# A change to a kernel

A Trainium2 kernel in raw Bass. Each change is traced through the code before it is run; then its result is given, and at the end why.

## The inputs

From the reference program:

~~~python
D_MODEL = 1024
BATCH = 1
SEQ = 1024
DEPTH = 1
HEAD_DIM = 64
H_GROUP = D_MODEL // 128
W_GROUP = H_GROUP * HEAD_DIM
N_GROUPS = 3
D_MIX = N_GROUPS * W_GROUP
D_IN = N_GROUPS * 4 * W_GROUP + H_GROUP
CHUNK = 64
N_LEFT_CHUNKS = 8
BAND = (N_LEFT_CHUNKS + 1) * CHUNK
REL_CLIP = 128
Q_BLOCK = 128
EPS = 1e-6
kernel_name = "hymba_style_sb_chunk_fox_hybrid"
_drawn_inputs = setup_inputs
def setup_inputs(seed: int = 0) -> dict:
    key = jax.random.key(seed)
    ks = jax.random.split(key, 10)
    f32 = jnp.float32
    x = jax.random.normal(ks[0], (BATCH, SEQ, D_MODEL), f32)
    norm_g = 1.0 + 0.02 * jax.random.normal(ks[1], (DEPTH, D_MODEL), f32)
    w_in = jax.random.normal(ks[2], (DEPTH, D_MODEL, D_IN), f32) * D_MODEL ** -0.5
    b_forget = 3.0 + 0.5 * jax.random.normal(ks[3], (DEPTH, H_GROUP), f32)
    q_norm_ch = 1.0 + 0.02 * jax.random.normal(ks[4], (DEPTH, HEAD_DIM), f32)
    k_norm_ch = 1.0 + 0.02 * jax.random.normal(ks[5], (DEPTH, HEAD_DIM), f32)
    q_norm_fox = 1.0 + 0.02 * jax.random.normal(ks[6], (DEPTH, HEAD_DIM), f32)
    k_norm_fox = 1.0 + 0.02 * jax.random.normal(ks[7], (DEPTH, HEAD_DIM), f32)
    rel_bias = 0.5 * jax.random.normal(ks[8], (DEPTH, H_GROUP, 2 * REL_CLIP + 1), f32)
    w_out = jax.random.normal(ks[9], (DEPTH, D_MIX, D_MODEL), f32) * D_MIX ** -0.5
    return {"x": x, "norm_g": norm_g, "w_in": w_in, "b_forget": b_forget,
            "q_norm_ch": q_norm_ch, "k_norm_ch": k_norm_ch,
            "q_norm_fox": q_norm_fox, "k_norm_fox": k_norm_fox,
            "rel_bias": rel_bias, "w_out": w_out}
def setup_inputs(seed=0):
    import zlib
    import numpy as np
    out = dict(_drawn_inputs(seed))
    spreads = {}
    factors = {'norm_g': 6.671,
     'q_norm_ch': 8.0,
     'k_norm_ch': 8.0,
     'q_norm_fox': 8.0,
     'k_norm_fox': 8.0,
     'rel_bias': 3.834}
    for name, (base, spread) in spreads.items():
        noise = np.random.default_rng([zlib.crc32(name.encode()), seed]).standard_normal(out[name].shape)
        drawn = base * np.exp(spread * noise) if base else spread * noise
        out[name] = __import__('jax').numpy.asarray(drawn.astype(out[name].dtype))
    for name, factor in factors.items():
        out[name] = (out[name] * factor).astype(out[name].dtype)
    return out
~~~

## The kernel

This version passes the check below. Parts that the changes do not touch are left out, as marked.

~~~python
from contextlib import ExitStack
import numpy as np
import concourse.bass as bass
from concourse import mybir
F32 = mybir.dt.float32
F32R = mybir.dt.float32r
ALU = mybir.AluOpType
ACT = mybir.ActivationFunctionType
AX = mybir.AxisListType
P = 128
SEQ = 1024
DM = 1024
HD = 64
HG = 8
WG = HG * HD
NGROUP = 3
DMIX = NGROUP * WG
RELW = 257
CHUNK = 64
WIN = 5
EPS = 1e-6
BIG_NEG = -1e30
KT = DM // P
TT = SEQ // P
MT = DMIX // P
PAIRS = NGROUP * HG // 2
PPG = HG // 2
NB = PAIRS * 2 * TT
HALF = 512
RING = 3
REVW = P * WIN + P
def group(n):
    return n // (2 * TT * PPG)
def slot(n):
    return (n // TT) % 2
# ... lines 36 to 38 left out
def score_parts(n):
    k0, nb = window(n)
    w = nb * P
    if w <= HALF:
        return 0, [(0, k0 * P, max(w, 256))]
    off = 256 if w == 640 else 0
    return off, [(off, k0 * P, HALF - off), (HALF, k0 * P + HALF - off, w + off - HALF)]
def chunks(n):
    nb = window(n)[1]
    return [(c, min(4, nb - c)) for c in range(0, nb, 4)]
CHUNK0 = [0]
for _n in range(NB):
# ... lines 51 to 93 stand in the diff
        return 1
    if step[0] == "mixed":
        return MT // 4
    return 0
TURN0, HI0 = {}, {}
_t = _h = 0
for _s in PLAN:
# ... lines 101 to 106 stand in the diff
    return PAIRS * KT + 2 * step[2]
def build(nc, x, norm_g, w_in, b_forget, q_norm_ch, k_norm_ch, q_norm_fox, k_norm_fox, rel_bias, w_out, out):
    decay_d = nc.dram_tensor("decay_scratch", (HG, SEQ), F32).ap()
    rev_d = nc.dram_tensor("bias_scratch", (HG, REVW), F32).ap()
    skew_d = nc.dram_tensor("skew_scratch", (HG, P, REVW), F32).ap()
    mix_d = nc.dram_tensor("mixed_scratch", (SEQ, DMIX), F32).ap()
    with ExitStack() as ctx:
        def sb(name, shape, dt=F32):
            return ctx.enter_context(nc.sbuf_tensor(name, shape, dt))
        def sem(name):
            return ctx.enter_context(nc.semaphore(name))
        big = sb("big", [P, 2 * MT * DM], F32R)
# ... lines 119 to 124 left out
        raw = sb("raw", [P, TT, HALF])
        stack = sb("stack", [P, 2, 3, SEQ], F32R)
        vst = sb("vst", [P, 2, TT, P], F32R)
        qks = sb("qks", [P, 2, TT, 2, HD])
        gate = sb("gate", [P, 2, TT, HD])
        zbuf = sb("zbuf", [P, 2, SEQ])
        rbuf = sb("rbuf", [P, 2, SEQ + 1])
        bias = sb("bias", [P, 2, SEQ])
        pt = sb("pt", [P, RING, 4, 2, P], F32R)
        mo = sb("mo", [P, 2, TT, HD])
        ident = sb("ident", [P, P])
# ... lines 136 to 141 left out
        gain = sb("gain", [P, NGROUP])
        small = sb("small", [P, 4, 4])
        xs = sb("xs", [P, 2, 2])
        ms = sb("ms", [P, 32])
        rs = sb("rs", [P, 32])
        mhalf = sb("mhalf", [P, 32])
        bf = sb("bf", [HG, 1])
        psS = ctx.enter_context(nc.psum_tensor("psS", [P, 2, 2 * HALF], F32))
        psT = ctx.enter_context(nc.psum_tensor("psT", [P, 2, HALF], F32))
        psO = ctx.enter_context(nc.psum_tensor("psO", [P, HALF], F32))
        psP = ctx.enter_context(nc.psum_tensor("psP", [P, HALF], F32))
        mixin = raw[:, :, :].rearrange("p a b -> p (a b)")
# ... lines 154 to 160 left out
        s_rs = sem("s_rs")
        s_xn = sem("s_xn")
        s_wld = [sem(f"s_wld{i}") for i in range(3)]
        s_whi = sem("s_whi")
        s_wlo = sem("s_wlo")
        s_turn = sem("s_turn")
# ... lines 167 to 172 stand in the diff
        s_ss = sem("s_ss")
        s_qn = sem("s_qn")
        s_vhi = sem("s_vhi")
        s_vlo = sem("s_vlo")
        s_ge = sem("s_ge")
        s_gr = sem("s_gr")
        s_gate = sem("s_gate")
        s_scores = sem("s_scores")
        s_sig = sem("s_sig")
        s_rem = sem("s_rem")
        s_w = sem("s_w")
        s_z = sem("s_z")
        s_nm = sem("s_nm")
        s_exp = sem("s_exp")
        s_pv = sem("s_pv")
# ... lines 188 to 194 stand in the diff
        s_fd = sem("s_fd")
        s_fa = sem("s_fa")
        s_sp = sem("s_sp")
        s_wf = sem("s_wf")
        s_scr = sem("s_scr")
# ... lines 200 to 206 stand in the diff
        s_xr = [sem("s_xr0"), sem("s_xr1")]
        wf_raw = mo[:, 0, 0, :].rearrange("p (k c) -> p k c", k=KT)
        wf_hl = [pt[:, 0, i, 0, 0:KT * HG].rearrange("p (k c) -> p k c", k=KT) for i in range(2)]
        f_rows = [bias[0:HG, 0, :], bias[0:HG, 1, :], rbuf[0:HG, 0, 0:SEQ], rbuf[0:HG, 1, 0:SEQ]]
        rel_row = wraw[0:HG, 0, 0:RELW]
# ... lines 212 to 219 stand in the diff
        def last_turn(step):
            return TURN0[step] + turns_of(step)
        def bias_loads(n):
            return n // (2 * TT) - PPG + 1
        block = ctx.enter_context(nc.Block())
        @block.sync
        def _(sp):
            with nc.allow_non_contiguous_dma(reason="a few thousand single elements, once"):
                sp.dma_start(gx[:, :], norm_g[0].rearrange("(k p) -> p k", p=P)).then_inc(s_gain, 16)
                for t in range(2):
                    sp.dma_start(zbuf[:, t, :], x[0, t * P:(t + 1) * P, :]).then_inc(s_x[t], 16)
                for t, (q, k) in enumerate(((q_norm_ch, k_norm_ch), (q_norm_fox, k_norm_fox))):
                    sp.dma_start(gain[0:HD, t + 1:t + 2], q.rearrange("a d -> d a")).then_inc(s_gain, 16)
                    sp.dma_start(gain[HD:P, t + 1:t + 2], k.rearrange("a d -> d a")).then_inc(s_gain, 16)
# ... lines 234 to 239 stand in the diff
                    g, jj = divmod(j, PPG)
                    src = w_in[0, k * P:(k + 1) * P, g * 4 * WG:(g + 1) * 4 * WG].rearrange(
                        "p (f c) -> p f c", f=4)[:, :, jj * P:(jj + 1) * P]
                    dst = wraw[:, c % 3, :].rearrange("p (f c) -> p f c", f=4)
                elif c < PAIRS * KT + 2 * MT:
                    k, i = divmod(c - PAIRS * KT, 2)
                    src = w_out[0, k * P:(k + 1) * P, i * HALF:(i + 1) * HALF]
# ... lines 247 to 249 left out
                if c == 0:
                    sp.wait_ge(s_revd, 2)
# ... lines 252 to 254 left out
            for step in PLAN:
                if step[0] == "x" and step[1] + 2 < TT:
                    t = step[1] + 2
                    sp.wait_ge(s_turn, 2 * (t - 1))
                    sp.dma_start(zbuf[:, t % 2, :], x[0, t * P:(t + 1) * P, :]).then_inc(s_x[t % 2], 16)
                if step[0] == "x" and step[1] == TT - 1:
                    sp.wait_ge(s_revd, 2)
                    sp.dma_start(rev_d, rev_row).then_inc(s_scr, 16)
                    for c in range(3):
                        load_weights(c)
                if step[0] == "forget":
                    sp.wait_ge(s_scr, 16)
                    for h in range(HG):
                        sp.dma_start(skew_d[h], rev_d[h:h + 1, :].broadcast_to([P, REVW])).then_inc(s_skew, 16)
                    sp.wait_ge(s_fd, 4)
                    sp.dma_start(decay_d, f_rows[0]).then_inc(s_scr, 16)
# ... lines 271 to 278 stand in the diff
                    if j > PPG:
                        sp.wait_ge(s_z, nslot((j - 1) * 2 * TT + (s + 1) * TT)[1])
                    head = 2 * (j % PPG) + s
                    if j // PPG == 1:
                        src = bass.AP(skew_d[head].tensor, head * P * REVW + P - 1, [[REVW - 1, P], [1, P * WIN]])
                        sp.dma_start(bias[:, s, 0:P * WIN], src).then_inc(s_bias[s], 16)
# ... lines 285 to 312 stand in the diff
            nc.gpsimd.memset(foldm[:, :], 0.0).then_inc(s_const, 1)
            nc.gpsimd.memset(bias[:, 0, 0:386], 0.0).then_inc(s_const, 1)
            nc.gpsimd.memset(mhalf[:, :], -0.5).then_inc(s_const, 1)
            nc.gpsimd.memset(rbuf[:, :, SEQ:SEQ + 1], 1.0).then_inc(s_const, 1)
            pool.wait_ge(s_const, 5)
            nc.gpsimd.affine_select(out=ident[:, :], in_=ident[:, :], compare_op=ALU.not_equal, fill=1.0,
                                    base=0, pattern=[[-1, P]], channel_multiplier=1).then_inc(s_const, 1)
            nc.gpsimd.affine_select(out=foldm[:, :], in_=foldm[:, :], compare_op=ALU.not_equal, fill=1.0,
                                    base=0, pattern=[[-1, HD]], channel_multiplier=1).then_inc(s_const, 1)
# ... lines 322 to 324 left out
            nc.gpsimd.affine_select(out=foldm[:, :], in_=foldm[:, :], compare_op=ALU.not_equal, fill=1.0,
                                    base=-HD, pattern=[[-1, HD]], channel_multiplier=1).then_inc(s_const, 1)
            for step in PLAN:
                if step[0] == "x":
                    t = step[1]
                    pool.wait_ge(s_ms, t + 1)
# ... lines 331 to 354 stand in the diff
            nc.scalar.activation(identr[:, :], ident[:, :], ACT.Copy).then_inc(s_const, 1)
            nc.scalar.activation(mask[:, :], bias[:, 0, 0:386], ACT.Copy).then_inc(s_const, 1)
            act.wait_ge(s_gain, 6 * 16)
            act.wait_ge(s_fd, 1)
            for step in PLAN:
                kind = step[0]
                if kind == "x":
# ... lines 362 to 367 left out
                    for u in range(2):
                        m = TURN0[step] + u
                        act.wait_ge(s_turn, m + 1)
                        for i in range(4):
                            k = 4 * u + i
                            ins = nc.scalar.activation(hT[0][:, k, t * P:(t + 1) * P], psT[:, m % 2, i * P:(i + 1) * P],
                                                       ACT.Copy, scale=gx[:, k:k + 1])
                        ins.then_inc(s_hi, 1)
                if kind == "forget":
                    act.wait_ge(s_wf, 16)
                    nc.scalar.activation(wf_hl[0], wf_raw, ACT.Copy).then_inc(s_fa, 1)
# ... lines 379 to 381 left out
                    nc.scalar.activation(f_rows[2], f_rows[2], ACT.Exp, scale=-1.0).then_inc(s_fa, 1)
                    act.wait_ge(s_fa, 3)
                    nc.scalar.activation(f_rows[3], f_rows[2], ACT.Ln, bias=1.0).then_inc(s_fa, 1)
                if kind in ("weights", "wout"):
                    for i in range(1 if kind == "weights" else 2):
                        c = wchunk(step) + i
# ... lines 388 to 453 stand in the diff
                    w = window(n)[1] * P
                    src = psS[:, n % 2, off:off + w]
                    q = n % 4
                    if group(n) == 0:
                        if n >= 2:
                            act.wait_ge(s_turn, last_turn(("turn", n - 2)))
                        act.wait_ge(s_scores, n + 1)
                        nc.scalar.activation(zbuf[:, n % 2, 0:w], src, ACT.Sigmoid)
                        nc.scalar.activation(rbuf[:, n % 2, 0:w], src, ACT.Sigmoid, scale=-1.0).then_inc(s_sig, 1)
# ... lines 463 to 495 left out
        def _(dve):
# ... lines 497 to 505 left out
            for step in PLAN:
                kind = step[0]
                if kind == "x":
# ... lines 509 to 515 left out
                    for u in range(2):
                        m = TURN0[step] + u
                        dve.wait_ge(s_hi, HI0[step] + u + 1)
                        for i in range(4):
                            k = 4 * u + i
                            ins = nc.vector.scalar_tensor_tensor(
# ... lines 522 to 525 left out
                if kind == "forget":
# ... lines 527 to 535 left out
                    nc.vector.tensor_tensor_scan(out=f_rows[0], data0=f_rows[2], data1=f_rows[2], initial=0.0,
                                                 op0=ALU.add, op1=ALU.bypass).then_inc(s_fd, 1)
                if kind in ("weights", "wout"):
                    for i in range(1 if kind == "weights" else 2):
                        c = wchunk(step) + i
                        if kind == "weights":
                            hi, lo = (by_head(w[:, step[2], :]) for w in wpair)
                            src = wraw[:, c % 3, :].rearrange("p (f h c) -> p f h c", f=4, h=2)
                        else:
                            hi, lo = (w[:, step[2], i * HALF:(i + 1) * HALF] for w in wo)
                            src = wraw[:, c % 3, :]
# ... lines 547 to 598 stand in the diff
                    w = window(n)[1] * P
                    q = n % 4
                    if group(n) == 0:
                        dve.wait_ge(s_sig, n + 1)
                        rem = rbuf[:, n % 2, 0:w]
                        nc.vector.memset(rbuf[:, n % 2, w:w + 1], 1.0).then_inc(s_rem, 1)
                        back = rem[:, ::-1]
                        nc.vector.tensor_tensor_scan(out=back, data0=back, data1=back, initial=1.0,
                                                     op0=ALU.mult, op1=ALU.bypass).then_inc(s_rem, 1)
                        dve.wait_ge(s_rem, 2 * n + 2)
                        nc.vector.tensor_tensor(zbuf[:, n % 2, 0:w], zbuf[:, n % 2, 0:w],
                                                rbuf[:, n % 2, 1:w + 1], ALU.mult).then_inc(s_w, 1)
                    else:
# ... lines 612 to 620 left out
                        add = bias[:, slot(n), 0:w] if group(n) == 2 else bias[:, slot(n), P * WIN - w:P * WIN]
# ... lines 622 to 633 left out
                if kind == "turn":
                    n = step[1]
                    for u, (c, nb) in enumerate(chunks(n)):
                        m = TURN0[step] + u
                        ci = CHUNK0[n] + u
                        dve.wait_ge(s_hi, HI0[step] + u + 1)
                        nc.vector.tensor_tensor(pt[:, ci % RING, 0:nb, 1, :],
                                                psT[:, m % 2, 0:nb * P].rearrange("p (b q) -> p b q", b=nb),
                                                pt[:, ci % RING, 0:nb, 0, :].bitcast(F32),
                                                ALU.subtract).then_inc(s_evac, 1)
                if kind == "fold":
                    n = step[1]
# ... lines 646 to 655 stand in the diff
                        nc.vector.reciprocal(small[:, n % 4, 3:4], small[:, n % 4, 2:3]).then_inc(s_rd, 1)
                        dve.wait_ge(s_rd, i + 1)
                    dve.wait_ge(s_turn, m + 1)
                    src = psT[:, m % 2, 0:HD]
                    if group(n):
                        nc.vector.scalar_tensor_tensor(out=mo[:, s, b, :], in0=src, scalar=small[:, n % 4, 3:4],
                                                       in1=gate[:, s, b, :], op0=ALU.mult,
                                                       op1=ALU.mult).then_inc(s_evac, 1)
                    else:
                        nc.vector.tensor_tensor(mo[:, s, b, :], src, gate[:, s, b, :], ALU.mult).then_inc(s_evac, 1)
                if kind == "mixed":
                    t = step[1]
                    for u in range(MT // 4):
                        m = TURN0[step] + u
                        dve.wait_ge(s_hi, HI0[step] + u + 1)
                        nc.vector.tensor_tensor(mixT[t % 2][1][:, u * HALF:(u + 1) * HALF], psT[:, m % 2, :],
                                                mixT[t % 2][0][:, u * HALF:(u + 1) * HALF].bitcast(F32),
                                                ALU.subtract).then_inc(s_evac, 1)
                if kind == "out":
# ... lines 675 to 681 stand in the diff
            pe.wait_ge(s_const, 11)
            for step in PLAN:
                kind = step[0]
                if kind == "x":
                    t = step[1]
                    pe.wait_ge(s_xn, t + 1)
                    for u in range(2):
                        m = TURN0[step] + u
                        if m >= 2:
                            pe.wait_ge(s_evac, m - 1)
                        for i in range(4):
                            ins = nc.tensor.transpose(psT[:, m % 2, i * P:(i + 1) * P],
                                                      zbuf[:, t % 2, (4 * u + i) * P:(4 * u + i + 1) * P], ident[:, :])
                        ins.then_inc(s_turn, 1)
                if kind == "forget":
                    pe.wait_ge(s_fd, 2)
                    pe.wait_ge(s_evac, 2 * TT)
                    for u in range(2):
                        for i, (a, b) in enumerate(((0, 0), (0, 1), (1, 0))):
                            for k in range(KT):
                                ins = nc.tensor.matmul(psS[0:HG, 0, u * HALF:(u + 1) * HALF], wf_hl[a][:, k, :],
                                                       hT[b][:, k, u * HALF:(u + 1) * HALF],
# ... lines 704 to 742 stand in the diff
                            pe.wait_ge(s_z, bc)
                        else:
                            pe.wait_ge(s_sig, a)
                    qs = stack[:, s, 0, b * P:(b + 1) * P]
                    off, parts = score_parts(n)
                    for pi, (col, key, w) in enumerate(parts):
                        dst = psS[:, n % 2, col:col + w]
                        last = pi == len(parts) - 1
                        masked = group(n) != 1 and last
                        nc.tensor.matmul(dst, qs, stack[:, s, 1, key:key + w], start=True, stop=False)
                        ins = nc.tensor.matmul(dst, qs, stack[:, s, 2, key:key + w], start=False, stop=not masked)
                        if masked:
                            end = off + P * (b + 1) if b else 256
                            m0 = (1 if b else 1 + P) - (group(n) == 2)
                            ins = nc.tensor.matmul(psS[:, n % 2, end - 256:end], identr[:, :], mask[:, m0:m0 + 256],
                                                   start=False, stop=True)
                    ins.then_inc(s_scores, 1)
                if kind == "values":
# ... lines 761 to 768 stand in the diff
                        ci = CHUNK0[n] + u
                        pe.wait_ge(s_evac, TURN0[("turn", n)] + u + 1)
                        for i in range(nb):
                            ins = nc.tensor.matmul(psO[:, 0:2 * P], vst[:, s, k0 + c + i, :],
                                                   pt[:, ci % RING, i, :, :], start=(c + i == 0),
                                                   stop=(c + i == total - 1))
                        ins.then_inc(s_pv, 1)
                if kind == "turn":
# ... lines 777 to 782 left out
                    for u, (c, nb) in enumerate(chunks(n)):
                        m = TURN0[step] + u
                        pe.wait_ge(s_evac, m - 1)
                        for i in range(nb):
                            ins = nc.tensor.transpose(psT[:, m % 2, i * P:(i + 1) * P],
# ... lines 788 to 796 left out
                if kind == "mixed":
                    t = step[1]
                    pe.wait_ge(s_mx[t % 2], 16 * (t // 2 + 1))
                    for u in range(MT // 4):
                        m = TURN0[step] + u
                        pe.wait_ge(s_evac, m - 1)
                        for i in range(4):
                            c = (t % 2) * DMIX + (4 * u + i) * P
                            ins = nc.tensor.transpose(psT[:, m % 2, i * P:(i + 1) * P], mixin[:, c:c + P], ident[:, :])
# ... lines 806 to 823 left out
def kernel(**inputs):
# ... lines 825 to 830 left out
    for name in _INS:
        a = _np.ascontiguousarray(inputs[name])
        arrays[f"in_{name}_dram"] = a
        args.append(nc.dram_tensor(f"in_{name}_dram", a.shape, _mybir.dt.from_np(a.dtype), kind="ExternalInput").ap())
    args.append(nc.dram_tensor("out_0_dram", (1, SEQ, DM), _mybir.dt.float32, kind="ExternalOutput").ap())
# ... lines 836 to 838 left out
~~~

## The check

Each version is built for the chip and then run in the instruction-level simulator with its race detector on. The run must end, and the outputs must be finite and agree with the reference within bounds. A version can fail by a data race, a semaphore race, a deadlock, NaN or inf, wrong values, a read of memory that it has not written, or a refusal by the build. The simulator fills memory that was never written with NaN and refuses most reads of bytes that still belong to an earlier tile.

## Change 1, to the kernel above

~~~diff
--- before.py
+++ after.py
@@ -51,43 +51,63 @@
     CHUNK0.append(CHUNK0[-1] + len(chunks(_n)))
 def plan():
     steps = [("x", t) for t in range(TT)] + [("forget", 0)]
-    steps += [("weights", 0, k) for k in range(KT)] + [("project", 0, t) for t in range(TT)]
-    steps += [("heads", 0, 0)]
+    steps += [("weights", 0, k) for k in range(KT)]
+    for t in range(TT):
+        steps += [("project", 0, t, 0, KT), ("raw", 0, t)]
     steps += [("weights", 1, k) for k in range(KT)]
+    steps += [("heads", 0, 0, 0)]
     for n in range(NB + 3):
         j, r = divmod(n, 2 * TT)
+        parts = []
+        if n < NB and j + 1 < PAIRS:
+            at, end = UNIT0[r], UNIT0[r + 1]
+            while at < end:
+                t, k = divmod(at, KT)
+                k1 = min(KT, k + end - at)
+                parts.append([("project", j + 1, t, k, k1)] + ([("raw", j + 1, t)] if k1 == KT else []))
+                at += k1 - k
         if n < NB:
             steps.append(("scores", n))
+        if n >= 3:
+            steps.append(("fold", n - 3))
         if 2 <= n < NB + 2:
             steps.append(("values", n - 2))
+        if parts:
+            steps += parts[0]
         if 1 <= n < NB + 1:
             steps.append(("turn", n - 1))
-        if n >= 3:
-            steps.append(("fold", n - 3))
+        for p in parts[1:]:
+            steps += p
         if n >= NB:
             continue
-        if r == 2:
-            steps.append(("heads", j, 1))
-        if 3 <= r < 3 + TT and j + 1 < PAIRS:
-            steps.append(("project", j + 1, r - 3))
-        if r == 11 and j + 1 < PAIRS and (j + 1) // PPG > 0:
-            steps.append(("stats", j + 1))
-        if r == 12 and j + 1 < PAIRS:
-            steps.append(("heads", j + 1, 0))
-        if r >= 12 and j + 2 < PAIRS:
-            steps += [("weights", j + 2, k) for k in (2 * (r - 12), 2 * (r - 12) + 1)]
-        if 3 <= r < 3 + MT and j + 1 == PAIRS:
-            steps += [("wout", 0, r - 3)]
+        if r == 1:
+            steps += [("heads", j, 0, 1), ("heads", j, 1, 0)]
+        if r == 3:
+            steps.append(("heads", j, 1, 1))
+        if j + 1 < PAIRS:
+            if r in (9, 15) and j + 1 >= PPG:
+                steps.append(("stats", j + 1, r // 15))
+            if r == 11:
+                steps.append(("heads", j + 1, 0, 0))
+        if r in (14, 15) and j + 2 < PAIRS:
+            steps += [("weights", j + 2, k) for k in range(4 * (r - 14), 4 * (r - 13))]
+        if r < MT and j + 1 == PAIRS:
+            steps += [("wout", 0, r)]
     steps.append(("mixed", 0))
     for t in range(TT):
         if t + 1 < TT:
             steps.append(("mixed", t + 1))
         steps.append(("out", t))
     return steps
+UNITS = [0, 6, 5, 5, 4, 4, 3, 3, 7, 6, 5, 5, 4, 4, 3, 0]
+UNIT0 = [sum(UNITS[:r]) for r in range(2 * TT + 1)]
+assert UNIT0[-1] == KT * TT
 PLAN = plan()
 def turns_of(step):
-    if step[0] in ("x", "heads"):
+    if step[0] == "x":
         return 2
+    if step[0] == "heads":
+        return 1
     if step[0] == "turn":
         return len(chunks(step[1]))
     if step[0] == "fold":
@@ -101,6 +121,8 @@
     TURN0[_s], HI0[_s] = _t, _h
     _t += turns_of(_s)
     _h += turns_of(_s) if _s[0] != "fold" else 0
+HEADS = {s: i for i, s in enumerate(s for s in PLAN if s[0] == "heads")}
+HEADS_A = sum(s[1] < PPG for s in HEADS)
 def wchunk(step):
     if step[0] == "weights":
         return step[1] * KT + step[2]
@@ -167,6 +189,7 @@
         s_hi = sem("s_hi")
         s_evac = sem("s_evac")
         s_proj = sem("s_proj")
+        s_wk = sem("s_wk")
         s_raw = sem("s_raw")
         s_sq = sem("s_sq")
         s_sum = sem("s_sum")
@@ -188,7 +211,7 @@
         s_oc = sem("s_oc")
         s_os = sem("s_os")
         s_rd = sem("s_rd")
-        s_mo = [sem("s_mo0"), sem("s_mo1")]
+        s_mo = [sem(f"s_mo{i}") for i in range(4)]
         s_bias = [sem("s_bias0"), sem("s_bias1")]
         s_corner = sem("s_corner")
         s_f = sem("s_f")
@@ -200,7 +223,7 @@
         s_skew = sem("s_skew")
         s_rev = sem("s_rev")
         s_revd = sem("s_revd")
-        s_out = sem("s_out")
+        s_out = [sem("s_out0"), sem("s_out1")]
         s_mx = [sem("s_mx0"), sem("s_mx1")]
         s_oacc = sem("s_oacc")
         s_res = sem("s_res")
@@ -212,8 +235,8 @@
         rev_row = raw[0:HG, 0:2, :].rearrange("p a b -> p (a b)")[:, 0:REVW]
         def by_head(w):
             return w.rearrange("p (h f c) -> p f h c", h=2, f=4)
-        def part(f, s):
-            return raw[:, :, (4 * s + f) * HD:(4 * s + f + 1) * HD]
+        def part(f, s, u):
+            return raw[:, 4 * u:4 * u + 4, (4 * s + f) * HD:(4 * s + f + 1) * HD]
         def nslot(n):
             a = 2 * TT * PPG
             return min(n, a), max(0, n - a)
@@ -234,6 +257,19 @@
                 sp.dma_start(bf[:, :], b_forget.rearrange("a h -> h a")).then_inc(s_gain, 16)
             sp.dma_start(wf_raw, w_in[0, :, NGROUP * 4 * WG:].rearrange("(k p) c -> p k c", p=P)).then_inc(s_wf, 16)
             sp.dma_start(rel_row, rel_bias[0]).then_inc(s_rev, 16)
+            def load_mixed(t):
+                if t % 4 == 0:
+                    sp.wait_ge(s_mo[t // 2], 16 * PAIRS)
+                    sp.wait_ge(s_mo[t // 2 + 1], 16 * PAIRS)
+                if t >= 2:
+                    sp.wait_ge(s_turn, last_turn(("mixed", t - 2)))
+                sp.dma_start(mixin[:, (t % 2) * DMIX:(t % 2 + 1) * DMIX],
+                             mix_d[t * P:(t + 1) * P, :]).then_inc(s_mx[t % 2], 16)
+                if t < 2:
+                    sp.wait_ge(s_turn, last_turn(("turn", NB - 2 + t)))
+                else:
+                    sp.wait_ge(s_res, t - 1)
+                sp.dma_start(zbuf[:, t % 2, :], x[0, t * P:(t + 1) * P, :]).then_inc(s_xr[t % 2], 16)
             def load_weights(c):
                 if c < PAIRS * KT:
                     j, k = divmod(c, KT)
@@ -271,8 +307,8 @@
                 if step[0] in ("weights", "wout"):
                     for i in range(1 if step[0] == "weights" else 2):
                         load_weights(wchunk(step) + i + 3)
-                if step[0] == "heads" and step[1] >= PPG:
-                    _, j, s = step
+                if step[0] == "heads" and step[1] >= PPG and step[3] == 0:
+                    _, j, s, _ = step
                     if j == PPG and s == 0:
                         sp.wait_ge(s_skew, 16 * HG)
                         sp.wait_ge(s_scr, 32)
@@ -285,28 +321,23 @@
                     else:
                         sp.dma_start(bias[:, s, :], decay_d[head:head + 1, :].broadcast_to([P, SEQ])
                                      ).then_inc(s_bias[s], 16)
-                if step[0] == "fold" and step[1] % TT == TT - 1:
-                    n = step[1]
-                    h = n // TT
+                if step[0] == "fold" and step[1] % 4 == 3:
+                    n = step[1]
+                    h, u = n // TT, n % TT // 4
                     sp.wait_ge(s_evac, last_turn(step))
-                    sp.dma_start(mix_d[:, h * HD:(h + 1) * HD].rearrange("(t p) c -> p t c", p=P),
-                                 mo[:, slot(n), :, :]).then_inc(s_mo[slot(n)], 16)
-                if step[0] == "mixed":
-                    t = step[1]
-                    if t == 0:
-                        sp.wait_ge(s_mo[0], 16 * PAIRS)
-                        sp.wait_ge(s_mo[1], 16 * PAIRS)
-                    if t >= 2:
-                        sp.wait_ge(s_turn, last_turn(("mixed", t - 2)))
-                        sp.wait_ge(s_out, 16 * (t - 1))
-                    sp.dma_start(mixin[:, (t % 2) * DMIX:(t % 2 + 1) * DMIX],
-                                 mix_d[t * P:(t + 1) * P, :]).then_inc(s_mx[t % 2], 16)
-                    sp.dma_start(zbuf[:, t % 2, :], x[0, t * P:(t + 1) * P, :]).then_inc(s_xr[t % 2], 16)
+                    sp.dma_start(mix_d[u * HALF:(u + 1) * HALF, h * HD:(h + 1) * HD].rearrange("(t p) c -> p t c", p=P),
+                                 mo[:, slot(n), 4 * u:4 * u + 4, :]).then_inc(s_mo[2 * u + slot(n)], 16)
+                    if n == NB - 5:
+                        for t in range(2):
+                            load_mixed(t)
                 if step[0] == "out":
                     t = step[1]
+                    if t + 2 < TT:
+                        load_mixed(t + 2)
                     sp.wait_ge(s_res, t + 1)
-                    sp.dma_start(out[0, t * P:(t + 1) * P, :], zbuf[:, t % 2, :]).then_inc(s_out, 16)
-            sp.wait_ge(s_out, 16 * TT)
+                    sp.dma_start(out[0, t * P:(t + 1) * P, :], rbuf[:, t % 2, 0:SEQ]).then_inc(s_out[t % 2], 16)
+            for o in s_out:
+                sp.wait_ge(o, 16 * (TT // 2))
         @block.gpsimd
         def _(pool):
             nc.gpsimd.memset(ident[:, :], 0.0).then_inc(s_const, 1)
@@ -331,24 +362,26 @@
                     nc.gpsimd.tensor_tensor(xs[:, t % 2, 1:2], xs[:, t % 2, 0:1], mhalf[:, 0:1],
                                             ALU.pow).then_inc(s_rs, 1)
                 if step[0] == "stats":
-                    pool.wait_ge(s_ss, 2 * (step[1] - PPG + 1))
-                    nc.gpsimd.tensor_tensor(rs[:, :], ms[:, :], mhalf[:, :], ALU.pow).then_inc(s_rs, 1)
+                    _, j, u = step
+                    pool.wait_ge(s_ss, 2 * (j - PPG) + u + 1)
+                    nc.gpsimd.tensor_tensor(rs[:, 16 * u:16 * u + 16], ms[:, 16 * u:16 * u + 16], mhalf[:, 0:16],
+                                            ALU.pow).then_inc(s_rs, 1)
                 if step[0] == "heads":
-                    _, j, s = step
-                    h = 2 * j + s
-                    if j < PPG:
-                        pool.wait_ge(s_ge, h + 1)
-                    else:
-                        pool.wait_ge(s_gr, 2 * (h - 2 * PPG) + 2)
-                    nc.gpsimd.tensor_tensor(gate[:, s, :, :], gate[:, s, :, :],
-                                            part(3, s), ALU.mult).then_inc(s_gate, 1)
-                    if j // PPG == 1:
+                    _, j, s, u = step
+                    i = HEADS[step]
+                    pool.wait_ge(s_ge, i + 1)
+                    if j >= PPG:
+                        pool.wait_ge(s_gr, 2 * (i - HEADS_A) + 2)
+                    nc.gpsimd.tensor_tensor(gate[:, s, 4 * u:4 * u + 4, :], gate[:, s, 4 * u:4 * u + 4, :],
+                                            part(3, s, u), ALU.mult).then_inc(s_gate, 1)
+                    if j // PPG == 1 and u == 0:
                         jj = j - PPG
                         pool.wait_ge(s_bias[s], 16 * (jj + 1))
-                        pool.wait_ge(s_gate, h + 1)
+                        pool.wait_ge(s_gate, i + 1)
                         nc.gpsimd.memset(bias[0:CHUNK, s, P * WIN - CHUNK:P * WIN], BIG_NEG).then_inc(s_corner, 1)
-                        pool.wait_ge(s_corner, 2 * (h - 2 * PPG) + 1)
+                        pool.wait_ge(s_corner, 2 * (2 * jj + s) + 1)
                         nc.gpsimd.memset(bias[CHUNK:P, s, 0:CHUNK], BIG_NEG).then_inc(s_corner, 1)
+                        pool.wait_ge(s_corner, 2 * (2 * jj + s) + 2)
         @block.scalar
         def _(act):
             act.wait_ge(s_const, 9)
@@ -388,66 +421,66 @@
                         if kind == "weights":
                             dst = by_head(wpair[0][:, step[2], :])
                             src = wraw[:, c % 3, :].rearrange("p (f h c) -> p f h c", f=4, h=2)
-                            if step[1] and step[2] == 0:
-                                act.wait_ge(s_proj, TT * step[1])
+                            if step[1]:
+                                act.wait_ge(s_wk, KT * (step[1] - 1) + step[2] + 1)
                         else:
                             dst = wo[0][:, step[2], i * HALF:(i + 1) * HALF]
                             src = wraw[:, c % 3, :]
                             if step[2] == 0:
-                                act.wait_ge(s_proj, TT * PAIRS)
+                                act.wait_ge(s_wk, KT * PAIRS)
                         act.wait_ge(s_wld[c % 3], 16 * (c // 3 + 1))
                         nc.scalar.activation(dst, src, ACT.Copy).then_inc(s_whi, 1)
-                if kind == "project":
+                if kind == "raw":
                     _, j, t = step
                     i = j * TT + t
-                    act.wait_ge(s_proj, i + 1)
-                    if t == 0 and j:
-                        act.wait_ge(s_vlo, 2 * j)
-                        act.wait_ge(s_gate, 2 * j)
+                    if t < TT - 1:
+                        act.wait_ge(s_proj, j * (TT - 1) + t + 1)
+                    else:
+                        act.wait_ge(s_wk, KT * (j + 1))
+                    if t % 4 == 0 and j:
+                        used = HEADS[("heads", j - 1, 1, t // 4)]
+                        act.wait_ge(s_vlo, used + 1)
+                        act.wait_ge(s_gate, used + 1)
                         if j <= PPG:
-                            act.wait_ge(s_turn, last_turn(("heads", j - 1, 1)))
+                            act.wait_ge(s_turn, last_turn(("heads", j - 1, 1, t // 4)))
                         else:
-                            act.wait_ge(s_qn, 2 * (j - PPG))
+                            act.wait_ge(s_qn, used - HEADS_A + 1)
                     if i == 0:
                         act.wait_ge(s_scr, 16)
                     nc.scalar.activation(raw[:, t, :], psP[:, :], ACT.Copy).then_inc(s_raw, 1)
                 if kind == "stats":
-                    j = step[1]
-                    act.wait_ge(s_raw, TT * (j + 1))
-                    for s in range(2):
-                        if j > PPG:
-                            act.wait_ge(s_turn, last_turn(("heads", j - 1, s)))
-                        nc.scalar.activation(qks[:, s, :, :, :].rearrange("p t f c -> p t (f c)"),
-                                             raw[:, :, 2 * s * P:2 * s * P + P], ACT.Square).then_inc(s_sq, 1)
+                    _, j, u = step
+                    if j > PPG:
+                        act.wait_ge(s_turn, last_turn(("heads", j - 1, 1, u)))
+                    nc.scalar.activation(qks[:, :, 4 * u:4 * u + 4, :, :].rearrange("p s t f c -> p t s (f c)"),
+                                         raw[:, 4 * u:4 * u + 4, :].rearrange("p t (s c) -> p t s c", s=2)[:, :, :, 0:P],
+                                         ACT.Square).then_inc(s_sq, 1)
                 if kind == "heads":
-                    _, j, s = step
-                    h = 2 * j + s
+                    _, j, s, u = step
                     g = j // PPG
-                    if j == 0:
-                        act.wait_ge(s_raw, TT)
-                    for u in range(2):
-                        m = TURN0[step] + u
-                        cols = slice(u * HALF, (u + 1) * HALF)
-                        if u == 0 and j:
-                            act.wait_ge(s_scores, (j - 1) * 2 * TT + (s + 1) * TT)
-                        act.wait_ge(s_turn, m + 1)
-                        nc.scalar.activation(stack[0:HD, s, 0, cols], psT[0:HD, m % 2, :], ACT.Copy,
-                                             scale=gain[0:HD, g:g + 1])
-                        nc.scalar.activation(stack[0:HD, s, 1, cols], psT[HD:P, m % 2, :], ACT.Copy,
-                                             scale=gain[HD:P, g:g + 1])
-                        nc.scalar.activation(stack[HD:P, s, 2, cols], psT[HD:P, m % 2, :], ACT.Copy,
-                                             scale=gain[HD:P, g:g + 1]).then_inc(s_hi, 1)
+                    m = TURN0[step]
+                    cols = slice(u * HALF, (u + 1) * HALF)
+                    last = (j - 1) * 2 * TT + (s + 1) * TT
                     if j:
-                        act.wait_ge(s_pv, CHUNK0[(j - 1) * 2 * TT + (s + 1) * TT])
-                    nc.scalar.activation(vst[:, s, :, 0:HD], part(2, s),
-                                         ACT.Copy).then_inc(s_vhi, 1)
+                        act.wait_ge(s_scores, last)
+                    act.wait_ge(s_turn, m + 1)
+                    nc.scalar.activation(stack[0:HD, s, 0, cols], psT[0:HD, m % 2, :], ACT.Copy,
+                                         scale=gain[0:HD, g:g + 1])
+                    nc.scalar.activation(stack[0:HD, s, 1, cols], psT[HD:P, m % 2, :], ACT.Copy,
+                                         scale=gain[HD:P, g:g + 1])
+                    nc.scalar.activation(stack[HD:P, s, 2, cols], psT[HD:P, m % 2, :], ACT.Copy,
+                                         scale=gain[HD:P, g:g + 1]).then_inc(s_hi, 1)
                     if j:
-                        act.wait_ge(s_evac, last_turn(("fold", (j - 1) * 2 * TT + (s + 1) * TT - 1)))
-                    graw = part(3, s)
+                        act.wait_ge(s_pv, CHUNK0[last])
+                    nc.scalar.activation(vst[:, s, 4 * u:4 * u + 4, 0:HD], part(2, s, u), ACT.Copy).then_inc(s_vhi, 1)
+                    if j:
+                        act.wait_ge(s_evac, last_turn(("fold", last - TT + 4 * u + 3)))
                     if g == 0:
-                        nc.scalar.activation(gate[:, s, :, :], graw, ACT.Sigmoid).then_inc(s_ge, 1)
+                        nc.scalar.activation(gate[:, s, 4 * u:4 * u + 4, :], part(3, s, u),
+                                             ACT.Sigmoid).then_inc(s_ge, 1)
                     else:
-                        nc.scalar.activation(gate[:, s, :, :], graw, ACT.Exp, scale=-1.0).then_inc(s_ge, 1)
+                        nc.scalar.activation(gate[:, s, 4 * u:4 * u + 4, :], part(3, s, u), ACT.Exp,
+                                             scale=-1.0).then_inc(s_ge, 1)
                 if kind == "scores":
                     n = step[1]
                     off, _ = score_parts(n)
@@ -547,52 +580,49 @@
                         dve.wait_ge(s_whi, c + 1)
                         nc.vector.tensor_tensor(lo, src, hi.bitcast(F32), ALU.subtract).then_inc(s_wlo, 1)
                 if kind == "stats":
-                    j = step[1]
+                    _, j, u = step
+                    i = 2 * (j - PPG) + u
+                    half = ms[:, 16 * u:16 * u + 16]
+                    dve.wait_ge(s_sq, i + 1)
                     for s in range(2):
-                        i = 2 * (j - PPG) + s
-                        dve.wait_ge(s_sq, i + 1)
-                        nc.vector.tensor_reduce(ms[:, 16 * s:16 * s + 16],
-                                                qks[:, s, :, :, :].rearrange("p t f c -> p (t f) c"), AX.X,
-                                                ALU.add).then_inc(s_sum, 1)
-                        dve.wait_ge(s_sum, i + 1)
-                        nc.vector.tensor_scalar(ms[:, 16 * s:16 * s + 16], ms[:, 16 * s:16 * s + 16], 1.0 / HD, EPS,
-                                                ALU.mult, ALU.add).then_inc(s_ss, 1)
+                        ins = nc.vector.tensor_reduce(half[:, 8 * s:8 * s + 8], qks[:, s, 4 * u:4 * u + 4, :, :].rearrange(
+                            "p t f c -> p (t f) c"), AX.X, ALU.add)
+                    ins.then_inc(s_sum, 1)
+                    dve.wait_ge(s_sum, i + 1)
+                    nc.vector.tensor_scalar(half, half, 1.0 / HD, EPS, ALU.mult, ALU.add).then_inc(s_ss, 1)
                 if kind == "heads":
-                    _, j, s = step
-                    h = 2 * j + s
+                    _, j, s, u = step
                     g = j // PPG
+                    i = HEADS[step]
+                    m = TURN0[step]
+                    cols = slice(u * HALF, (u + 1) * HALF)
                     if g:
-                        dve.wait_ge(s_rs, TT + j - PPG + 1)
+                        dve.wait_ge(s_rs, TT + 2 * (j - PPG) + u + 1)
+                        r = rs[:, 16 * u + 8 * s:16 * u + 8 * s + 8].rearrange("p (t f) -> p t f", f=2)
                         for f in range(2):
-                            r = rs[:, 16 * s:16 * s + 16].rearrange("p (t f) -> p t f", f=2)[:, :, f:f + 1]
-                            ins = nc.vector.tensor_tensor(
-                                qks[:, s, :, f, :], part(f, s),
-                                r.broadcast_to([P, TT, HD]), ALU.mult)
+                            ins = nc.vector.tensor_tensor(qks[:, s, 4 * u:4 * u + 4, f, :], part(f, s, u),
+                                                          r[:, :, f:f + 1].broadcast_to([P, TT // 2, HD]), ALU.mult)
                         ins.then_inc(s_qn, 1)
-                    for u in range(2):
-                        m = TURN0[step] + u
-                        cols = slice(u * HALF, (u + 1) * HALF)
-                        dve.wait_ge(s_hi, HI0[step] + u + 1)
-                        nc.vector.scalar_tensor_tensor(
-                            out=stack[HD:P, s, 0, cols], in0=psT[0:HD, m % 2, :], scalar=gain[0:HD, g:g + 1],
-                            in1=stack[0:HD, s, 0, cols].bitcast(F32), op0=ALU.mult, op1=ALU.subtract)
-                        nc.vector.scalar_tensor_tensor(
-                            out=stack[HD:P, s, 1, cols], in0=psT[HD:P, m % 2, :], scalar=gain[HD:P, g:g + 1],
-                            in1=stack[HD:P, s, 2, cols].bitcast(F32), op0=ALU.mult, op1=ALU.subtract)
-                        nc.vector.scalar_tensor_tensor(
-                            out=stack[0:HD, s, 2, cols], in0=psT[HD:P, m % 2, :], scalar=gain[HD:P, g:g + 1],
-                            in1=stack[HD:P, s, 2, cols].bitcast(F32), op0=ALU.mult, op1=ALU.subtract
-                        ).then_inc(s_evac, 1)
-                    dve.wait_ge(s_vhi, h + 1)
-                    nc.vector.tensor_tensor(vst[:, s, :, HD:P], part(2, s),
-                                            vst[:, s, :, 0:HD].bitcast(F32), ALU.subtract).then_inc(s_vlo, 1)
+                    dve.wait_ge(s_hi, HI0[step] + 1)
+                    nc.vector.scalar_tensor_tensor(
+                        out=stack[HD:P, s, 0, cols], in0=psT[0:HD, m % 2, :], scalar=gain[0:HD, g:g + 1],
+                        in1=stack[0:HD, s, 0, cols].bitcast(F32), op0=ALU.mult, op1=ALU.subtract)
+                    nc.vector.scalar_tensor_tensor(
+                        out=stack[HD:P, s, 1, cols], in0=psT[HD:P, m % 2, :], scalar=gain[HD:P, g:g + 1],
+                        in1=stack[HD:P, s, 2, cols].bitcast(F32), op0=ALU.mult, op1=ALU.subtract)
+                    nc.vector.scalar_tensor_tensor(
+                        out=stack[0:HD, s, 2, cols], in0=psT[HD:P, m % 2, :], scalar=gain[HD:P, g:g + 1],
+                        in1=stack[HD:P, s, 2, cols].bitcast(F32), op0=ALU.mult, op1=ALU.subtract
+                    ).then_inc(s_evac, 1)
+                    dve.wait_ge(s_vhi, i + 1)
+                    nc.vector.tensor_tensor(vst[:, s, 4 * u:4 * u + 4, HD:P], part(2, s, u),
+                                            vst[:, s, 4 * u:4 * u + 4, 0:HD].bitcast(F32), ALU.subtract).then_inc(s_vlo, 1)
                     if g:
-                        i = 2 * (h - 2 * PPG)
-                        dve.wait_ge(s_ge, h + 1)
-                        nc.vector.tensor_scalar(gate[:, s, :, :], gate[:, s, :, :], 3.0e38, 1.0, ALU.min,
-                                                ALU.add).then_inc(s_gr, 1)
-                        dve.wait_ge(s_gr, i + 1)
-                        nc.vector.reciprocal(gate[:, s, :, :], gate[:, s, :, :]).then_inc(s_gr, 1)
+                        gh = gate[:, s, 4 * u:4 * u + 4, :]
+                        dve.wait_ge(s_ge, i + 1)
+                        nc.vector.tensor_scalar(gh, gh, 3.0e38, 1.0, ALU.min, ALU.add).then_inc(s_gr, 1)
+                        dve.wait_ge(s_gr, 2 * (i - HEADS_A) + 1)
+                        nc.vector.reciprocal(gh, gh).then_inc(s_gr, 1)
                 if kind == "scores":
                     n = step[1]
                     off, _ = score_parts(n)
@@ -646,10 +676,10 @@
                     b = n % TT
                     s = slot(n)
                     m = TURN0[step]
-                    if b == 0:
+                    if b % 4 == 0:
                         if n >= 2 * TT:
-                            dve.wait_ge(s_mo[s], 16 * (n // (2 * TT)))
-                        dve.wait_ge(s_gate, n // TT + 1)
+                            dve.wait_ge(s_mo[2 * (b // 4) + s], 16 * (n // (2 * TT)))
+                        dve.wait_ge(s_gate, HEADS[("heads", n // (2 * TT), s, b // 4)] + 1)
                     if group(n):
                         i = nslot(n)[1]
                         dve.wait_ge(s_exp, i + 1)
@@ -675,7 +705,11 @@
                     t = step[1]
                     dve.wait_ge(s_oacc, t + 1)
                     dve.wait_ge(s_xr[t % 2], 16 * (t // 2 + 1))
-                    nc.vector.tensor_tensor(zbuf[:, t % 2, :], psS[:, t % 2, :], zbuf[:, t % 2, :],
+                    if t < 2:
+                        dve.wait_ge(s_w, 2 * TT * PPG)
+                    else:
+                        dve.wait_ge(s_out[t % 2], 16 * (t // 2))
+                    nc.vector.tensor_tensor(rbuf[:, t % 2, 0:SEQ], psS[:, t % 2, :], zbuf[:, t % 2, :],
                                             ALU.add).then_inc(s_res, 1)
         @block.tensor
         def _(pe):
@@ -704,39 +738,41 @@
                                                        start=(i == 0 and k == 0), stop=(i == 2 and k == KT - 1))
                     ins.then_inc(s_f, 1)
                 if kind == "project":
-                    _, j, t = step
+                    _, j, t, k0, k1 = step
                     i = j * TT + t
-                    if t == 0:
-                        pe.wait_ge(s_wlo, KT * (j + 1))
-                    if i:
+                    if i and k0 == 0:
                         pe.wait_ge(s_raw, i)
-                    for k in range(KT):
+                    for k in range(k0, k1):
+                        if t == 0:
+                            pe.wait_ge(s_wlo, KT * j + k + 1)
                         for q, (a, b) in enumerate(((0, 0), (0, 1), (1, 0))):
                             ins = nc.tensor.matmul(psP[:, :], hT[a][:, k, t * P:(t + 1) * P], wpair[b][:, k, :],
                                                    start=(k == 0 and q == 0), stop=(k == KT - 1 and q == 2))
-                    ins.then_inc(s_proj, 1)
+                        if t == TT - 1:
+                            ins.then_inc(s_wk, 1)
+                    if k1 == KT and t < TT - 1:
+                        ins.then_inc(s_proj, 1)
                 if kind == "heads":
-                    _, j, s = step
+                    _, j, s, u = step
+                    m = TURN0[step]
                     if j < PPG:
-                        pe.wait_ge(s_raw, TT * (j + 1))
+                        pe.wait_ge(s_raw, TT * j + 4 * u + 4)
                     else:
-                        pe.wait_ge(s_qn, 2 * (j - PPG) + s + 1)
-                    for u in range(2):
-                        m = TURN0[step] + u
-                        pe.wait_ge(s_evac, m - 1)
-                        for i in range(4):
-                            t = 4 * u + i
-                            if j < PPG:
-                                src = raw[:, t, 2 * s * P:2 * s * P + P]
-                            else:
-                                src = qks[:, s, t, :, :].rearrange("p f c -> p (f c)")
-                            ins = nc.tensor.transpose(psT[:, m % 2, i * P:(i + 1) * P], src, ident[:, :])
-                        ins.then_inc(s_turn, 1)
+                        pe.wait_ge(s_qn, HEADS[step] - HEADS_A + 1)
+                    pe.wait_ge(s_evac, m - 1)
+                    for i in range(4):
+                        t = 4 * u + i
+                        if j < PPG:
+                            src = raw[:, t, 2 * s * P:2 * s * P + P]
+                        else:
+                            src = qks[:, s, t, :, :].rearrange("p f c -> p (f c)")
+                        ins = nc.tensor.transpose(psT[:, m % 2, i * P:(i + 1) * P], src, ident[:, :])
+                    ins.then_inc(s_turn, 1)
                 if kind == "scores":
                     n = step[1]
                     s, b = slot(n), n % TT
-                    if b == 0:
-                        pe.wait_ge(s_evac, last_turn(("heads", n // (2 * TT), s)))
+                    if b % 4 == 0:
+                        pe.wait_ge(s_evac, last_turn(("heads", n // (2 * TT), s, b // 4)))
                     if n >= 2:
                         a, bc = nslot(n - 1)
                         if group(n - 2):
@@ -761,8 +797,8 @@
                     n = step[1]
                     s = slot(n)
                     k0, total = window(n)
-                    if n % TT == 0:
-                        pe.wait_ge(s_vlo, n // TT + 1)
+                    if n % 4 == 0:
+                        pe.wait_ge(s_vlo, HEADS[("heads", n // (2 * TT), s, n % TT // 4)] + 1)
                     if n:
                         pe.wait_ge(s_os, n)
                     for u, (c, nb) in enumerate(chunks(n)):
~~~

### Trace

1. The hunks, in order.
 - `plan()`: project is cut into (t, k0, k1) pieces with separate `raw` steps, heads into (j, s, u), stats into (j, u); fold moves ahead of values; `UNITS`, `turns_of`.
 - `HEADS`, `HEADS_A`; new semaphores `s_wk`, four `s_mo`, two `s_out`; `part(f, s, u)`.
 - SP: `load_mixed` (`mixin`, `zbuf`), half-head `mo` stores, output DMA from `rbuf`.
 - Pool: half stats, half gates, corner wait.
 - ACT: weights wait on `s_wk`; raw, stats, heads by halves.
 - DVE: the same halves, fold waits, out into `rbuf`.
 - PE: project, heads, scores and values waits.

2. The plan. `UNITS` prefix sums are 0,0,6,11,16,20,24,27,30,37,43,48,53,57,61,64,64, so the assert holds. raw(j+1,t) lands at r=2 for t=0, r=8 for t=3, r=9 for t=4 and r=14 for t=7. stats(j+1,0) at r=9 and heads(j+1,0,0) at r=11 follow raw 3; stats(j+1,1) at r=15 follows raw 7. Heads order per pair is (0,0), (0,1), (1,0), (1,1), and all pairs below 4 come first, so `HEADS_A`=16 is a true offset.

3. Project. The open `psP` group spans steps, but `psP` is its own bank; the Trainium skill (PSUM page) confines `first_mm` clearing to the bank of the output, so intervening scores or transposes do not disturb it. `if i and k0 == 0: pe.wait_ge(s_raw, i)` guards each restart. `s_proj` gains 7 per pair, matching `j * (TT - 1) + t + 1`; tile 7 uses `s_wk`, 8 per pair, matching `KT * (j + 1)`.

4. Is a weight overwritten early? weights(j+2,k) waits `KT*(step[1]-1)+step[2]+1`, the t=7 use of that k by pair j+1, whose three products precede the increment. At r=14 the parts (units 61 to 63) come before the weights step, so there is no forward wait. `wo` waits for 96, the last use of `hT` and `wpair`, all in pair 10.

5. `raw` reuse. raw(j,0) at r=2 waits vlo, gate and turn (or `s_qn`) of heads(j-1,1,0), placed at r=1; raw(j,4) at r=9 waits heads(j-1,1,1), at r=3. Each is the last heads step on its half. Closed.

6. The removed `act.wait_ge(s_raw, TT * (j + 1))` in stats: can Square read `raw[:,7]` while ACT's own copy is unfinished? Issue order alone would not close it. At r=14 raw(j,7) precedes turn(n-1) in the plan; DVE's evacuation there waits `s_hi` from ACT instructions issued later than the copy. At r=15 the fold takes one turn, then turn's first m waits `s_evac >= m-1`, which includes the last evacuation of the r=14 turn. ACT's turn work must consume `s_turn` from this; its lines are left out, though DVE's `HI0[step] + u + 1` shows `s_hi` comes through this route. The kernel's x step increments `s_hi` only on the fourth of four activations, and ScalarE is strict FIFO by the Trainium skill (PSUM page), so a later increment covering earlier work is the convention. Stats then follows turn in the plan. For u=0, raw(j,4) waits project 4, which waited for raw 3. It closes through the turn chain, with some reliance on that left-out ACT wait.

7. Square overwrites `qks[:, :, 4u:4u+4]`: the last readers are the transposes of heads(j-1,0,u) and (1,u), and ACT waits the latter's turn. The output viewed as [P,4,2,128] matches the input's [P,4,2,128]. `ms` half holds s, t, f in 8-column runs; `r` reads 16u+8s, viewed [4,2]: consistent. Counts `s_sq`, `s_sum`, `s_ss` go by i = 2(j-4)+u; `s_rs` by 8+i+1.

8. Heads. For heads(j,0,0) at r=11 of pair j-1: scores through slot 0 ended at r=7, their values at r=9, fold 3 at r=6. For (1,0) at r=1: values of 16j-1 is issued in that same step group before heads. For (1,1) at r=3: fold 16j-1 ran at r=2. No forward wait. The removed j=0 raw wait is carried by `s_turn`, since PE first waits `s_raw >= 8j+4u+4`.

9. Scores with b<4 touch key columns below 512 even after `max(w, 256)`, so waiting only on u=0 is enough; b=4 waits u=1. Values use the same split of `vst`. The lines of `window` are left out; the masks and the bias slices show it causal.

10. Bias and gates. Loads at u=0 are one per head; corner increments run 2(2jj+s)+1 and +2 in plan order. Gate counts use i, with `s_gr` at 2(i-16)+1 and +2. The order fold, then values, keeps values(n-2) before turn(n-1), so the `pt` ring relation is unchanged; the `psO` evacuation lines are left out.

11. `mo` stores: semaphore 2u+slot; DVE waits `16*(n // 16)` before rewriting the half, so increments of one semaphore never overlap. Rows u*512 onward and `mo[:, s, 4u:4u+4]` agree in shape.

12. Does early `load_mixed` overwrite live `raw`? Load 0 writes flat 0..1535, rows 0 to 2, after both u=0 stores, whose folds waited gate (11,1,0). Load 1 writes rows 3 to 5, and Pool's gate (11,1,1) reads rows 4 to 7; the `s_mo` waits do not cover that. Between the two loads SP waits `last_turn(("turn", 190))`. At n=191 fold 188 precedes turn 190; turn 190 has seven blocks, two chunks, and its second transpose group waits for fold 188's evacuation. Fold 188 has b=4 and waits exactly `HEADS[(11,1,1)] + 1`. The suspected race closes.

13. SP blocks inside the fold 187 step until turns 190 and 191. Those need no later SP work: weight loads ended by r=11 and `mo` waits refer to pair 10. `zbuf[0]` and `zbuf[1]` are freed by those very turns. No cycle.

14. Tail. Load t+2 waits mixed(t) turns and `s_res` t+1, both before it. Rows 512 onward wait `s_mo[2]` and `s_mo[3]` at 192 when t=4. `rbuf` is written after `s_w` reaches 64, the end of group 0; t≥2 waits `s_out[t%2]` at 16*(t//2). Final waits of 64 match four outputs each. Whether unprinted lines use `rbuf` in later groups is left out; the printed ones do not.

15. Weighing: no fault was found. The riskiest new access is load 1 of `mixin` against Pool's last gate product, closed by fold 188's `s_gate` wait through the turn 190 wait. The remaining doubt lies in the same-engine read of step 6 and the left-out lines. The forecast is a pass.

Verdict before the run: it passes the check (chance of passing: 84 in 100).

### Result

The version passed the check.

## Why change 1 passed

A near version failed with a semaphore race:

~~~text
SemaphoreRace: DVE (I-8000) waits for semaphore $155 s_out >= 96, which can be met by SP (I-498) (incremented it to 96) and also by SP (I-500) (incremented it to 112): on hardware the wait may pass after either.
~~~

From that version to this one:

~~~diff
--- before.py
+++ after.py
@@ -224,5 +224,5 @@
         s_rev = sem("s_rev")
         s_revd = sem("s_revd")
-        s_out = sem("s_out")
+        s_out = [sem("s_out0"), sem("s_out1")]
         s_mx = [sem("s_mx0"), sem("s_mx1")]
         s_oacc = sem("s_oacc")
@@ -336,6 +336,7 @@
                         load_mixed(t + 2)
                     sp.wait_ge(s_res, t + 1)
-                    sp.dma_start(out[0, t * P:(t + 1) * P, :], rbuf[:, t % 2, 0:SEQ]).then_inc(s_out, 16)
-            sp.wait_ge(s_out, 16 * TT)
+                    sp.dma_start(out[0, t * P:(t + 1) * P, :], rbuf[:, t % 2, 0:SEQ]).then_inc(s_out[t % 2], 16)
+            for o in s_out:
+                sp.wait_ge(o, 16 * (TT // 2))
         @block.gpsimd
         def _(pool):
@@ -708,5 +709,5 @@
                         dve.wait_ge(s_w, 2 * TT * PPG)
                     else:
-                        dve.wait_ge(s_out, 16 * (t - 1))
+                        dve.wait_ge(s_out[t % 2], 16 * (t // 2))
                     nc.vector.tensor_tensor(rbuf[:, t % 2, 0:SEQ], psS[:, t % 2, :], zbuf[:, t % 2, :],
                                             ALU.add).then_inc(s_res, 1)
~~~

The likeliest break is the reuse of `rbuf` by the output stores, because the change removes the wait that had spaced them.

In the near version SP issued store t after `s_res` reached t+1, without waiting for store t-1. DVE's wait before out step 7 was `16 * (t - 1)`, or 96, meant for stores 0 to 5. Store 6 needs only `s_res` at 7, so it can be in flight with store 5. The message fits that: I-498 brings `s_out` to 96, I-500 to 112, and nothing orders them.

With `s_out[t % 2]`, out step 7 waits `s_out[1]` at 48: stores 1, 3 and 5. Store 7, the next on that semaphore, needs `s_res` at 8, which DVE gives only after this wait. Store 5 likewise needs out step 5, which waited for store 3. So each semaphore has one store in flight, and 64 at the end covers four.

The earlier kernel kept one `s_out` safe through SP's own `sp.wait_ge(s_out, 16 * (t - 1))` before issuing the next store.

The deciding rule is in the message and the Trainium skill's DMA page: two DMAs in flight must not share one semaphore when a wait's value counts only the earlier of them, since partial completions of the later can fill the count.

The trace in hindsight. The forecast was right. Step 14 met the deciding lines: `s_out[t%2]` at `16*(t//2)`, and final waits of 64. It recorded the counts but not why no other store can meet them; step 11 made that check, for `s_mo` only. The last step ranked the `mixin` load as riskiest instead. Step 6 rested on the left-out ACT turn wait, step 9 on the left-out body of `window`, and steps 10 and 14 noted left-out lines. The pass settles these doubts for the simulator only; a chip was not run. Recounted: 16 `HEADS_A`, 187 for `NB - 5`, 192 for `s_mo` and 64 for `s_w` all hold.

To carry over. When a change drops the wait that spaced DMA stores sharing one semaphore, check for each waited value whether a later store can be issued both before that wait passes and before the stores it counts have completed; if one can, a semaphore for each of the alternating buffers is a cure, as here.
